# A change to a kernel

A Trainium2 kernel in raw Bass. Each change is traced through the code before it is run; then its result is given, and at the end why.

## The inputs

From the reference program:

~~~python
D_MODEL = 1024
BATCH = 1
SEQ = 512
DEPTH = 1
MIX_WIDTH = D_MODEL
MOBA_WIDTH = MIX_WIDTH // 2
MOBA_HEAD_DIM = 64
MOBA_HEADS = MOBA_WIDTH // MOBA_HEAD_DIM
MOBA_BLOCK = 256
MOBA_TOPK = 3
QUERY_CHUNK = 128
GDN_WIDTH = MIX_WIDTH - MOBA_WIDTH
GDN_HEAD_DIM = 128
GDN_HEADS = GDN_WIDTH // GDN_HEAD_DIM
GDN_CONV = 4
GDN_CHUNK = 64
IN_SPLITS = (MOBA_WIDTH,) * 4 + (GDN_WIDTH,) * 4 + (GDN_HEADS, GDN_HEADS)
IN_WIDTH = sum(IN_SPLITS)
RMS_EPS = 1e-6
NEG_INF = -1e30
A_HEADS = 4
A_DK = 128
A_DV = 128
A_CHUNK = 64
A_QK_W = A_HEADS * A_DK
A_V_W = A_HEADS * A_DV
B_HEADS = 8
B_KV_GROUPS = 2
B_HPG = B_HEADS // B_KV_GROUPS
B_HEAD_DIM = 64
B_Q_W = B_HEADS * B_HEAD_DIM
B_KV_W = B_KV_GROUPS * B_HEAD_DIM
CMP_LEN = 32
CMP_STRIDE = 16
CMP_HIDDEN = 256
SEL_LEN = 64
SEL_TOPK = 16
WINDOW = 512
Q_BLOCK = 128
FORCE_SCORE = 1e4
NEG = -1e30
ROPE_THETA = 500000.0
ROT_DIM = B_HEAD_DIM // 4
D_FF = 4 * D_MODEL
EPS = 1e-6
N_IN = int(sum(IN_SIZES))
def setup_inputs(seed=0):
    out = dict(first_inputs(seed))
    for name, value in second_inputs(seed + 1).items():
        if name != "x":
            out[name + "_2"] = value
    return out
def setup_inputs(seed=0):
    import zlib
    import numpy as np
    out = dict(_drawn_inputs(seed))
    spreads = {}
    factors = {'norm1_g_2': 5.4,
     'lb_param_2': 2.814,
     'hgrn_norm_g_2': 8.0,
     'cmp_pe_k_2': 8.0,
     'cmp_pe_v_2': 38.128,
     'cmp_w1_k_2': 2.87,
     'cmp_w2_k_2': 2.875,
     'norm2_g_2': 14.184,
     'final_g_2': 7.791}
    for name, (base, spread) in spreads.items():
        noise = np.random.default_rng([zlib.crc32(name.encode()), seed]).standard_normal(out[name].shape)
        drawn = base * np.exp(spread * noise) if base else spread * noise
        out[name] = __import__('jax').numpy.asarray(drawn.astype(out[name].dtype))
    for name, factor in factors.items():
        out[name] = (out[name] * factor).astype(out[name].dtype)
    return out
~~~

## The kernel

This version passes the check below. Parts that the changes do not touch are left out, as marked.

~~~python
from contextlib import ExitStack
import numpy as np
import concourse.bass as bass
from concourse import mybir
F32 = mybir.dt.float32
F32R = mybir.dt.float32r
I32 = mybir.dt.int32
ALU = mybir.AluOpType
ACT = mybir.ActivationFunctionType
AX = mybir.AxisListType.X
P = 128
T = 512
NT = T // P
D = 1024
KD = D // P
# ... lines 16 to 18 left out
H1, DH = 8, 64
HG, DG = 4, 128
N_CMP, CMP_C = 31, 32
# ... lines 22 to 68 left out
CONST_COLS, N_CONST = _columns(
    [("ident", P), ("tri", P), ("ones", P), ("future", P), ("rope_swap", P)]
    + [(f"level{s}", P) for s in LEVELS]
    + [("alibi", T), ("causal", T), ("cmp_hide", NT * CMP_C), ("cmp_keep", NT * CMP_C),
# ... lines 73 to 76 left out
def constant_table():
# ... lines 78 to 87 left out
    for g in (0, DH):
# ... lines 89 to 95 left out
    put("alibi", np.where(dist >= 0, 0.5 * dist, BIG))
# ... lines 97 to 103 left out
    d = np.arange(P) % DH
# ... lines 105 to 112 left out
def two_blocks(nc, units, consts, params, x, w_ba, norm_post, final_g, positions, pe_kv, w1_kv, w2_kv, out):
# ... lines 114 to 116 left out
    def sb(name, shape, dtype, at):
        return nc.alloc_sbuf_tensor_at(name, shape, dtype, offset=base + int(at * KB))
    with ctx:
# ... lines 120 to 122 left out
        R = sb("rstd_row", [P, T], F32, 11.5)
# ... lines 124 to 130 left out
        ht_lo = sb("ht_lo", [P, KD, T], F32R, 80)
        def const(name):
            a, b = CONST_COLS[name]
            return C[:, a:b]
        def param(name, k=0, n=1):
            a = PARAM_COLS[name][0] + k
            return PAR[:, a:a + n]
        ident = const("ident")
        PB = sb("feature_major", [P, 20, T], F32, 96)
        PA = sb("token_major", [P, 3, NT, NC], F32, 136)
        V1, Z1, DZ = PA[:, 0], PA[:, 1], PA[:, 2]
        xn = sb("normalized", [P, NT, D], F32, 160)
        wba = sb("w_ba_sb", [P, KD, 8], F32, 176)
        wba_hi = sb("w_ba_hi", [P, KD, P], F32R, 177)
        wba_lo = sb("w_ba_lo", [P, KD, P], F32R, 181)
        ba_row = sb("ba_row", [P, T], F32, 185)
        conv4 = sb("conv_sum", [P, 4, T], F32, 188)
        diag = sb("rstd_diagonal", [P, T], F32, 204)
        KM = sb("gdn_k_tok", [P, HG, NT, DG], F32, 160)
        VM = sb("gdn_v_tok", [P, HG, NT, DG], F32, 168)
        GO = sb("gdn_out", [P, NT, HG, DG], F32, 112)
        g_names = ("KT", "TG", "IB", "EG", "DEC", "AT", "INT", "QD", "KBG", "KDEC", "VB", "U", "TI", "S")
        G = {n: sb(f"gdn_{n}", [P, HG, DG], F32, 176 + 2 * i) for i, n in enumerate(g_names)}
# ... lines 154 to 160 stand in the diff
        alibi = [sb("alibi_even", [P, T], F32, 176), sb("alibi_odd", [P, T], F32, 200)]
        mixed = sb("mixed", [P, NT, D], F32, 96)
        post_w = sb("norm_post_sb", [P, D], F32, 196)
        acc = [nc.alloc_psum_tensor(f"acc{b}", [P, NC], F32) for b in range(4)]
        aux = [nc.alloc_psum_tensor(f"aux{b}", [P, NC], F32) for b in range(4)]
        consts_in, ident_in, params_in = sem("consts_in"), sem("ident_in"), sem("params_in")
        diag_ready, row_summed, row_ready = sem("diag_ready"), sem("row_summed"), sem("row_ready")
        x_in = [sem(f"x_in{q}") for q in range(4)]
        wait_passed = sem("wait_passed")
        small_in = sem("small_in")
        raw_in = [sem(f"raw_in{j}") for j in range(RING)]
        hi_split = sem("hi_split")
        w_split = sem("w_split")
        unit_used = sem("unit_used")
        acc_ready = [sem(f"acc_ready{b}") for b in range(3)]
        acc_out = [sem(f"acc_out{b}") for b in range(4)]
        dve = sem("dve_step")
        flipped = sem("flipped")
        flip_hi = sem("flip_hi")
        flip_lo = sem("flip_lo")
        stored = sem("stored")
        class Steps:
            def __init__(self, eng, semaphore):
# ... lines 184 to 204 left out
        def weight_piece(pe, unit, j, b, k0, hi, lo, slab, first, last, tokens_out):
# ... lines 206 to 210 left out
            for kk in range(2):
                k = k0 + kk
                cols = slice(b * P, (b + 1) * P)
# ... lines 214 to 260 left out
        def opening_slab(pe, unit, slab, tokens_out, count, chunk_ready, rows):
# ... lines 262 to 271 left out
            pe.wait_ge(diag_ready, rows + 1)
            nc.tensor.matmul(aux[0][:], const("ones"), diag[:], start=True, stop=True).then_inc(row_summed, 1)
# ... lines 274 to 299 left out
        def rstd_row(eng, step, rows):
# ... lines 301 to 305 left out
            eng.wait_ge(row_summed, rows + 1)
            nc.vector.tensor_copy(R[:], aux[0][:]).then_inc(row_ready, 1)
            eng.wait_ge(row_ready, rows + 1)
# ... lines 309 to 317 left out
        nmin, psum_, rs8 = small(0, 16), small(48, 16), small(80, 16)
        q_staged = sem("q_staged")
        scored = sem("scored")
        biased = sem("biased")
        probs = sem("probs_ready")
        probs_flipped = sem("probs_flipped")
        probs_out = sem("probs_out")
        weighed = sem("weighed")
        values_used = sem("values_used")
        STEPS = H1 * NT
        MOBA, SELECTED, WINDOW = 0, STEPS, 2 * STEPS
        class Banks:
            def __init__(self, scores, flips, values, q_st, pr, pt):
                self.scores, self.flips, self.values = scores, flips, values
                self.q_st, self.pr, self.pt, self.ring = q_st, pr, pt, len(scores)
                self.lag = max(1, self.ring - 2)
        def attention_on_tensor(pe, first, steps, B, keys, values, fill):
            def scores(n):
                if n >= steps:
                    return
                t = n % NT
                if n % 8 == 0:
                    pe.wait_ge(q_staged, first // 8 + n // 8 + 1)
# ... lines 341 to 348 stand in the diff
                    pe.wait_ge(probs_out, first + n - len(B.flips) + 1)
                for j in range(n % NT + 1):
                    done = nc.tensor.transpose(B.flips[n % len(B.flips)][:, j * P:(j + 1) * P],
                                               B.pr[:, n % B.ring, j * P:(j + 1) * P], ident)
                done.then_inc(probs_flipped, 1)
            def weigh(n):
                t = n % NT
                pe.wait_ge(probs_out, first + n + 1)
                back = min(n, len(B.values) - 1)
                pe.wait_ge(values_used, first + n - back + 1)
                for j in range(t + 1):
                    done = nc.tensor.matmul(B.values[n % len(B.values)][:, :DH],
                                            B.pt[:, n % 2, j * P:(j + 1) * P],
                                            values(n, j), start=j == 0, stop=j == t)
                done.then_inc(weighed, 1)
            for n in range(B.ring - 1):
                scores(n)
            for n in range(steps):
                scores(n + B.ring - 1)
                fill(n)
                flip(n)
                if n:
                    weigh(n - 1)
            weigh(steps - 1)
        def attention_on_scalar(act, first, steps, B, beside):
            def move(n):
                w = (n % NT + 1) * P
                act.wait_ge(probs_flipped, first + n + 1)
                nc.scalar.activation(B.pt[:, n % 2, :w], B.flips[n % len(B.flips)][:, :w],
                                     ACT.Copy).then_inc(probs_out, 1)
            for n in range(steps + B.lag):
                if n < steps:
# ... lines 381 to 384 left out
                    nc.scalar.activation(B.pr[:, n % B.ring, :w], B.pr[:, n % B.ring, :w], ACT.Exp,
                                         scale=-1.0, bias=nmin[:, m:m + 1],
                                         accum_out=psum_[:, m:m + 1]).then_inc(probs, 1)
                if n >= B.lag:
                    move(n - B.lag)
                beside(n)
        def attention_on_vector(eng, first, steps, B, step, stage, bias, gate, result, beside):
            def staged(pair):
                stage(pair, B.q_st[:, pair % 2]).then_inc(q_staged, 1)
            def negate(n):
                w, m = (n % NT + 1) * P, n % 16
                eng.wait_ge(scored, first + n + 2)
                if n >= B.ring:
                    eng.wait_ge(probs_flipped, first + n - B.ring + 1)
                alone(eng)
                nc.vector.tensor_tensor_reduce(
                    out=B.pr[:, n % B.ring, :w], in0=B.scores[n % B.ring][:, :w], in1=bias(n)[:, T - w:],
                    scale=1.0, scalar=3.0e38, op0=ALU.add, op1=ALU.min,
                    accum_out=nmin[:, m:m + 1]).then_inc(biased, 1)
            def finish(n):
                m = n % 16
                eng.wait_ge(probs, first + n + 1)
                step(nc.vector.reciprocal(rs8[:, m:m + 1], psum_[:, m:m + 1]))
                op = ALU.mult
                if gate is not None:
                    op = ALU.add
                    step(nc.vector.tensor_scalar(rs8[:, m:m + 1], rs8[:, m:m + 1], gate(n), None, ALU.mult))
                eng.wait_ge(weighed, first + n + 1)
                nc.vector.scalar_tensor_tensor(out=result(n), in0=B.values[n % len(B.values)][:, :DH],
                                               scalar=rs8[:, m:m + 1], in1=result(n),
                                               op0=ALU.mult, op1=op).then_inc(values_used, 1)
            staged(0)
            staged(1)
            for n in range(steps + B.ring):
                if n < steps:
                    negate(n)
                    if n % 8 == 2 and 8 < n < steps - 8:
                        staged(n // 8 + 1)
                if n >= B.ring:
                    finish(n - B.ring)
# ... lines 425 to 431 stand in the diff
        on = {n: sem(n) for n in names}
        def as_heads(bank):
            return bank[:].rearrange("p (h t) -> p h t", h=HG)
        def tile_of(buf, first, n):
            return buf[:, first:first + HG, bass.ts(n, P)]
        def heads(column):
            return column.rearrange("p (t h) -> p t h", h=HG)
        def spread(column, n):
            return column.unsqueeze(2).to_broadcast([P, HG, n])
        def each_head(table):
            return table.unsqueeze(1).to_broadcast([P, HG, table.shape[1]])
        moba_banks = Banks([aux[0], aux[1], acc[0], acc[1]], [aux[2], acc[2]], [aux[3], acc[3]], q_st1, pr1, pt1)
        PB2 = sb("feature_major_2", [P, 16, T], F32, 96)
        PA2 = sb("token_major_2", [P, 3, NT, NC], F32, 128)
        VH, AG, VSW = PA2[:, 0], PA2[:, 1], PA2[:, 2]
        YB = sb("y_b", [P, NT, NC], F32, 152)
        OA = sb("hgrn_out", [P, NT, HG, DG], F32, 152)
        hn = ("B", "E", "KD0", "KD1", "KT0", "KT1", "QL0", "QL1", "KL0", "KL1", "KTM", "AM", "SS", "SQ")
        HB = {n: sb(f"hgrn_{n}", [P, T], F32, 160 + 2 * i) for i, n in enumerate(hn)}
        LF = sb("hgrn_log_f", [P, HG, T], F32, 144)
        restart = sb("hgrn_restart", [P, T], F32, 188)
# ... lines 453 to 459 stand in the diff
        w2 = sb("cmp_w2", [P, 2, 2, P], F32, 128)
        hid4 = sb("cmp_hidden_4", [P, 2, 2, 4, CMP_C], F32, 130)
        hid = sb("cmp_hidden", [P, 2, 2, 2, CMP_C], F32, 132)
        pe = sb("cmp_positions", [P, 2, 16], F32, 133)
        kcz = sb("cmp_keys", [P, 2, CMP_C], F32, 133.25)
        sg = sb("branch_gates", [P, NT, N_GATE], F32, 133.5)
        vcz = sb("cmp_values", [P, 2, 4, DH], F32, 134)
        lc = sb("cmp_logits", [P, NT, 8, CMP_C], F32, 184)
        pc = sb("cmp_probs", [P, NT, 8, CMP_C], F32, 188)
        pct = sb("cmp_probs_t", [P, NT, 2, P], F32, 192)
        q_st2 = sb("q_staged_2", [P, 2, T], F32, 168)
        pr2 = sb("probs_2", [P, 2, T], F32, 172)
        pt2 = sb("probs_t_2", [P, 2, T], F32, 176)
# ... lines 473 to 479 stand in the diff
        ff_hi, ff_lo = sb("ff_hi", [P, 16, T], F32R, 96), sb("ff_lo", [P, 16, T], F32R, 128)
        ff_r, ff_s = sb("ff_relu", [P, 4, T], F32, 176), sb("ff_square", [P, 4, T], F32, 184)
        fin_w = sb("final_sb", [P, D], F32, 192)
        c1, c2, h_ss, h_rs = small(16, 4), small(20, 4), small(32, 16), small(48, 16)
        neg_c1, decs = small(28, 4), (small(24, 4), small(12, 4))
        mn16, sm16 = small(64, 16), small(80, 16)
        names2 = ("x2_squares normalized2 lb_in lb_tanh lb_done h_am gate_th h_th h_f h_lf h_b h_exps h_tail h_et "
                 "h_kl h_ktflip h_ktm h_attn h_kv h_states h_o h_oa h_summed rot_ready rot_used roped "
                 "cmp_moved cmp_blocks hid_out hid4_ready cmp_kv cmp_z c_scores c_shift c_exp c_probs "
                 "c_flip c_flip_out c_values c_out sine m_merged mt_hi_s mt_lo_s x3_squares "
                 "normalized3 square_s ffhi_s fflo_s x4_squares final_s trig_in gate_tanh v_scaled g_silu ya_ready hid_zero ").split()
        for n in names2:
            on[n] = sem(n)
        pos_in, fin_in, pe_in, w2_in = sem("pos_in"), sem("fin_in"), sem("pe_in"), sem("w2_in")
        w1_in = [sem(f"w1_in{j}") for j in range(2)]
        w1_used = sem("w1_used")
        CHUNKS = HG_CHUNK
        def chunked(buf):
            return buf[:].rearrange("p (t c s) -> p t c s", c=2, s=CHUNKS)
        ROPED = (12, 13, 14, 8, 9, 10, 11)
        N_ROPED = len(ROPED)
        def rotate(pe, bank, ch):
            nc.tensor.matmul(bank[:], const("rope_swap"), PB2[:, ch], start=True, stop=True)\
                .then_inc(on["rot_ready"], 1)
        def hgrn_head_on_tensor(pe, h, fill):
            KD, KT, QL, KL = (HB[f"{n}{h % 2}"] for n in ("KD", "KT", "QL", "KL"))
# ... lines 506 to 516 left out
            for t in range(NT):
                a, m, z = t * P, t * P + CHUNKS, (t + 1) * P
                qd = PB2[:, h]
# ... lines 520 to 547 left out
        def pe_second(pe):
# ... lines 549 to 589 left out
            for g in range(2):
                for hh in range(2):
                    done = nc.tensor.matmul(aux[3][:, g * DH:(g + 1) * DH], hid4[:, hh, g], w2[:, 1, hh, 0:DH],
# ... lines 593 to 595 left out
            for t in range(NT):
                for c in range(4):
                    o = aux[t // 2][:].rearrange("p (t g c k) -> p t c g k", t=2, g=2, c=4)[:, t % 2, c]
                    done = nc.tensor.matmul(o, PB2[:, 8 + c, t * P:(t + 1) * P], kcz[:], start=True, stop=True)
# ... lines 600 to 603 left out
                pe.wait_ge(on["c_probs"], a + 1)
                for t in range(2):
                    for g in range(2):
                        done = nc.tensor.transpose(aux[2 + a][:, (2 * t + g) * P:(2 * t + g + 1) * P],
                                                   pc[:, 2 * a + t, 4 * g:4 * g + 4], ident)
                done.then_inc(on["c_flip"], 1)
            for t in range(NT):
                pe.wait_ge(on["c_flip_out"], t // 2 + 1)
                if t >= 2:
                    pe.wait_ge(on["c_out"], t - 1)
                for g in range(2):
                    done = nc.tensor.matmul(aux[t % 2][:, g * 256:(g + 1) * 256], pct[:, t, g], vcz[:, g],
                                            start=True, stop=True)
                done.then_inc(on["c_values"], 1)
            pe.wait_ge(on["c_out"], NT)
            gates = [slab_in_pieces(pe, U_GATE + UPS * n, ht_hi, ht_lo, SLAB_GATE + n, False)
                     for n in range(1, GATE_SLABS)]
            halves = [slab_in_pieces(pe, U_BR + 2 * s, ya_hi, ya_lo, SLAB_BR + s, False, units=2) for s in range(2)]
            def branch_fill(n):
                if n < 48:
                    gates[n // 16](1)
                else:
                    halves[(n - 48) // 8](1)
# ... lines 627 to 633 stand in the diff
            with pe.Fori(0, 2) as s:
                weight_slab(pe, s * 2 + (U_BR + 4), yb_hi, yb_lo, s + (SLAB_BR + 2), False, units=2,
                            operand=(flip_lo, FLIP_B))
            weight_slab(pe, U_O2, mt_hi, mt_lo, SLAB_O2, True, operand=(on["mt_lo_s"], 1))
            fill = slab_in_pieces(pe, U_O2 + UPS, mt_hi, mt_lo, SLAB_O2 + 1, True)
            fill(6)
            for k in range(4):
                for t in range(NT):
                    if k == 0:
                        pe.wait_ge(acc_out[t], SLAB_O2 + 1)
                flip_chunk(pe, residual_chunk, k, FLIP3 + k)
            fill(10)
            weight_unit(pe, U_FF, 0, ht_hi, ht_lo, SLAB_FF, False, FLIP3)
            for k in range(4, KD):
                for t in range(NT):
                    if k == 4:
                        pe.wait_ge(acc_out[t], SLAB_O2 + 2)
                flip_chunk(pe, residual_chunk, k, FLIP3 + k)
            for j in range(1, UPS):
                weight_unit(pe, U_FF, j, ht_hi, ht_lo, SLAB_FF, False, FLIP3)
            with pe.Fori(1, FF1_SLABS) as i:
                weight_slab(pe, i * UPS + U_FF, ht_hi, ht_lo, i + SLAB_FF, False)
            for f in range(FF_HALVES):
# ... lines 657 to 663 left out
        def hgrn_exps_on_scalar(act, h):
# ... lines 665 to 667 left out
            nc.scalar.activation(HB["E"][:], HB["B"][:], ACT.Exp).then_inc(on["h_exps"], 1)
            if h >= 2:
                act.wait_ge(on["h_attn"], h - 1)
            nc.scalar.activation(HB[f"KD{h % 2}"][:], HB["B"][:], ACT.Exp, scale=-1.0).then_inc(on["h_exps"], 1)
# ... lines 672 to 683 left out
        def act_second(act):
# ... lines 685 to 693 left out
            nc.scalar.activation(PB2[:, 4:8], PB2[:, 4:8], ACT.Tanh, scale=0.5).then_inc(on["h_th"], 1)
            act.wait_ge(on["h_th"], 1)
            act.wait_ge(on["lb_done"], 1)
            for h in range(HG):
                nc.scalar.activation(LF[:, h], PB2[:, 4 + h], ACT.Ln, scale=c1[:, h:h + 1],
# ... lines 699 to 706 left out
            def move_tokens(kv, ch):
                for g in range(2):
                    src = PB2[g * DH:(g + 1) * DH, ch]
                    act.dma_start(kc2[0:DH, kv, g], src).then_inc(on["cmp_moved"], 16)
                    act.dma_start(kc2[DH:P, kv, g, 0:T - 1], src[:, 1:T]).then_inc(on["cmp_moved"], 16)
            for h in range(HG):
# ... lines 713 to 715 left out
                for b in range(4):
# ... lines 717 to 720 left out
                    else:
                        nc.scalar.activation(PB2[:, h * 4 + (8 + b)], acc[b][:], ACT.Copy).then_inc(acc_out[b], 1)
# ... lines 723 to 736 left out
            for kv in range(2):
# ... lines 738 to 751 left out
                if kv == 0:
                    flip_hi_part(act, ya_hi, 4, FLIP_A, lambda k: param("hgrn_norm"))
            for a in range(2):
                half = slice(2 * a, 2 * a + 2)
                act.wait_ge(on["c_shift"], a + 1)
                nc.scalar.activation(pc[:, half], lc[:, half], ACT.Exp).then_inc(on["c_exp"], 1)
            for a in range(2):
                half = slice(2 * a, 2 * a + 2)
# ... lines 760 to 774 left out
            attention_on_scalar(act, SELECTED, 2 * STEPS, branch_banks, gates_beside)
# ... lines 776 to 802 left out
        def dve_second(eng, step):
# ... lines 804 to 808 left out
            def rotary_tables():
# ... lines 810 to 812 left out
                step(V.tensor_scalar(ang, turns, const("inv_freq"), None, ALU.mult))
# ... lines 814 to 832 left out
            def feature_slab_out(i):
                for b in range(4):
                    wait_bank(eng, b, i + SLAB_B2, i * UPS + (U_B2 + UPS - 1))
                    V.tensor_tensor(PB2[:, i * 4 + b], acc[b][:], R[:], ALU.mult).then_inc(acc_out[b], 1)
# ... lines 837 to 851 left out
            def rotary(bank, n):
# ... lines 853 to 855 left out
                step(V.tensor_tensor(PB2[:, ch], PB2[:, ch], rope[:, 0], ALU.mult))
                eng.wait_ge(on["rot_used"], n + 2)
                V.tensor_tensor(PB2[:, ch], PB2[:, ch], turned, ALU.add).then_inc(on["roped"], 1)
                eng.wait_ge(on["roped"], n + 1)
            def hgrn_gates_on_vector(h):
                B, E, KD, KT, QL, KL = HB["B"], HB["E"], *(HB[f"{n}{h % 2}"] for n in ("KD", "KT", "QL", "KL"))
                q, k, dec = PB2[:, h], PB2[:, 4 + h], decs[h % 2]
# ... lines 863 to 865 left out
                V.tensor_tensor_scan(B[:], restart[:], LF[:, h], 0.0, ALU.mult,
# ... lines 867 to 870 left out
                b8 = B[:].rearrange("p (n s) -> p n s", s=CHUNKS)
# ... lines 872 to 884 left out
                end = slice(CHUNKS - 1, CHUNKS)
# ... lines 886 to 892 left out
            def hgrn_head_on_vector(h):
                one, dec = slice(h, h + 1), decs[h % 2]
# ... lines 895 to 899 left out
                mask = const("tri").bitcast(I32)
# ... lines 901 to 914 left out
                V.tensor_reduce(heads(h_ss)[:, :, one], HB["SQ"][:].rearrange("p (t d) -> p t d", t=NT),
                                AX, ALU.add).then_inc(on["h_summed"], 1)
            hgrn_gates_on_vector(0)
            hgrn_gates_on_vector(1)
            for h in range(HG):
                hgrn_head_on_vector(h)
                if h + 2 < HG:
                    hgrn_gates_on_vector(h + 2)
                if h == 1:
                    eng.wait_ge(on["sine"], 1)
                    for s in range(2):
                        step(V.tensor_tensor(rope[:, s], rope[:, s], R[:], ALU.mult))
                if h == 2:
                    for b in range(4):
                        eng.wait_ge(acc_out[b], SLAB_Q2 + 2)
                    V.tensor_tensor(PB2[:, 15], PB2[:, 15], R[:], ALU.mult).then_inc(on["v_scaled"], 1)
                if h >= 2:
                    for k in range(3):
                        rotary(aux[k], 3 * (h - 2) + k)
            rotary(aux[0], N_ROPED - 1)
            V.memset(hid[:], 0.0).then_inc(on["hid_zero"], 1)
            step(V.memset(kcz[:], 0.0))
# ... lines 937 to 947 stand in the diff
                tokens = kc2[:, kv].rearrange("p g (c l two) -> p l (g c) two", l=8, two=2)[:, :, :, 0]
                for ab in range(2):
                    done = V.tensor_tensor(
                        xc[:, kv, ab].rearrange("p l g c -> p l (g c)"), tokens,
                        pe[:, kv, 8 * ab:8 * ab + 8].unsqueeze(2).to_broadcast([P, 8, 2 * CMP_C]), ALU.add)
                    if ab == 0:
                        step(done)
                done.then_inc(on["cmp_blocks"], 1)
            eng.wait_ge(on["g_silu"], 1)
            for t in range(NT):
                step(V.tensor_tensor(OA[:, t], OA[:, t], spread(h_rs[:, t * HG:(t + 1) * HG], DG), ALU.mult))
                step(V.tensor_tensor(AG[:, t], AG[:, t], OA[:, t].rearrange("p h d -> p (h d)"), ALU.mult))
            V.memset(vcz[:], 0.0).then_inc(on["ya_ready"], 1)
            eng.wait_ge(on["ya_ready"], 1)
            flip_lo_part(eng, ya_hi, ya_lo, 4, FLIP_A, lambda k: param("hgrn_norm"))
            eng.wait_ge(on["hid_out"], 2)
            for hh in range(2):
                done = V.tensor_copy(hid4[:, hh], hid[:, 1, hh].unsqueeze(2).to_broadcast([P, 2, 4, CMP_C]))
                if hh == 0:
                    step(done)
            done.then_inc(on["hid4_ready"], 1)
            eng.wait_ge(on["gate_th"], 1)
            step(V.tensor_scalar(sg[:], sg[:], 0.5, 0.5, ALU.mult, ALU.add))
            eng.wait_ge(on["cmp_kv"], 1)
            for g in range(2):
                rows = slice(g * DH, (g + 1) * DH)
                step(V.tensor_copy(kcz[rows, g], aux[2][rows, g * CMP_C:(g + 1) * CMP_C]))
            for h in range(4):
                rows = slice(h * CMP_C, (h + 1) * CMP_C)
                done = V.tensor_copy(vcz[rows, :, h], aux[3][rows, 0:2 * DH].rearrange("p (g d) -> p g d", g=2))
# ... lines 978 to 980 left out
            def tables_of(name, a):
                table = const(name)[:, 2 * a * CMP_C:2 * (a + 1) * CMP_C].rearrange("p (t c) -> p t c", t=2)
# ... lines 983 to 987 left out
            for a in range(2):
                half = slice(2 * a, 2 * a + 2)
                eng.wait_ge(on["c_scores"], a + 1)
                for t in range(2):
                    step(V.scalar_tensor_tensor(
                        out=lc[:, 2 * a + t], in0=aux[a][:].rearrange("p (t h c) -> p t h c", t=2, h=8)[:, t],
                        scalar=-DH ** -0.5, in1=tables_of("cmp_hide", a)[:, t], op0=ALU.mult, op1=ALU.add))
# ... lines 995 to 997 left out
            for a in range(2):
                half = slice(2 * a, 2 * a + 2)
# ... lines 1000 to 1007 left out
            def scale_gate(n, b, gate, at):
                wait_bank(eng, b, SLAB_GATE + n, U_GATE + UPS * n + UPS - 1)
                V.tensor_tensor(gate[:, at + b], acc[b][:], R[:], ALU.mult).then_inc(acc_out[b], 1)
# ... lines 1011 to 1029 left out
            def branch_gate(n):
                a = branch_head(n) * 3 + 1 + n // STEPS
                return sg[:, n % NT, a:a + 1]
            def branch_result(n):
                a = branch_head(n) * DH
                return YB[:, n % NT, a:a + DH]
            eng.wait_ge(values_used, SELECTED + 1)
            attention_on_vector(eng, SELECTED, 2 * STEPS, branch_banks, step,
                                lambda pair, out: V.tensor_scalar(out, PB2[:, 8 + pair % 4], -DH ** -0.5, None, ALU.mult),
                                lambda n: const("causal"), branch_gate, branch_result, banks_beside)
# ... lines 1040 to 1091 left out
        def sp_rest(sp):
            rows = out.rearrange("(t p) d -> p t d", p=P)
            for t in range(NT):
                sp.wait_ge(on["final_s"], t + 1)
                sp.dma_start(rows[:, t], xn[:, t]).then_inc(stored, 16)
# ... lines 1097 to 1099 left out
        def _(sp):
            rows = x.rearrange("(t p) d -> p t d", p=P)
            def columns_in(q):
                cols = slice(q * 2 * P, (q + 1) * 2 * P)
                sp.dma_start(X[:, :, cols], rows[:, :, cols]).then_inc(x_in[q], 16)
# ... lines 1105 to 1139 left out
        def delta_tile_on_tensor(pe, n, fill):
# ... lines 1141 to 1145 left out
            nc.tensor.matmul(aux[0][:], const("ones"), G["TG"][:], start=True, stop=True)
            nc.tensor.matmul(aux[1][:], const("ones"), G["IB"][:], start=True, stop=True).then_inc(on["row_sums"], 1)
# ... lines 1148 to 1150 left out
            per_head(aux[3], lambda h: G["KT"][:, h],
                     lambda h: PB[:, h, bass.ts(n, P)]).then_inc(on["qk_ready"], 1)
# ... lines 1153 to 1191 left out
        def _(pe):
            for count in (*acc_ready, scored):
# ... lines 1194 to 1208 left out
            fill(2)
            pe.wait_ge(on["ba_row_out"], 1)
            for t in range(NT):
                done = nc.tensor.transpose(aux[3][:, t * 8:(t + 1) * 8], ba_row[0:8, t * P:(t + 1) * P],
                                           ident[0:8, 0:8])
            done.then_inc(on["ba_flipped"], 1)
            for n in range(12):
                fill(1)
                pe.wait_ge(on["conv_silu"], n + 2)
                if n >= 2:
                    pe.wait_ge(on["g_copy"], n - 1)
                for t in range(NT):
                    done = nc.tensor.transpose(aux[n % 2][:, t * P:(t + 1) * P],
                                               PB[:, n, t * P:(t + 1) * P], ident)
                done.then_inc(on["g_flip"], 1)
            pe.wait_ge(on["gate_sums"], 1)
            nc.tensor.matmul(aux[2][:, 0:16], const("tri"), gcol, start=True, stop=True)
            nc.tensor.matmul(aux[2][:, 16:32], const("ones"), gcol, start=True,
                             stop=True).then_inc(on["gate_cols"], 1)
            fill(2)
            pe.wait_ge(on["gate_done"], 1)
            for by_token in (False, True):
# ... lines 1231 to 1240 stand in the diff
            flip_on_tensor(pe, lambda t, k: PA[:, 1 + k // 4, t, (k % 4) * P:(k % 4 + 1) * P], KD, FLIP_MIXED)
            with pe.Fori(0, O1_SLABS) as i:
                weight_slab(pe, i * UPS + U_O1, ht_hi, ht_lo, i + SLAB_O1, True, operand=(flip_lo, FLIP_MIXED))
            pe_second(pe)
        def delta_tile_on_scalar(act, n):
            act.wait_ge(on["row_sums"], n + 1)
            nc.scalar.activation(G["EG"][:], aux[0][:], ACT.Exp).then_inc(on["e_ready"], 1)
            act.wait_ge(on["dec_in"], n + 1)
            nc.scalar.activation(G["DEC"][:], G["DEC"][:], ACT.Exp).then_inc(on["dec_ready"], 1)
            act.wait_ge(on["t0"], n + 1)
            nc.scalar.activation(G["TI"][:], aux[0][:], ACT.Copy).then_inc(on["t0_out"], 1)
            for m in range(6):
                act.wait_ge(on["x_ready"], n * 6 + m + 1)
                nc.scalar.activation(G["XS"][:], aux[1][:], ACT.Copy).then_inc(on["x_out"], 1)
            act.wait_ge(on["wt_ready"], n + 1)
            nc.scalar.activation(G["WN"][:], aux[0][:], ACT.Copy, scale=-1.0).then_inc(on["wn_out"], 1)
            act.wait_ge(on["vn_ready"], n + 1)
            nc.scalar.activation(G["VN"][:], aux[1][:], ACT.Copy).then_inc(on["vn_out"], 1)
        @block.scalar
        def _(act):
            for count in (*acc_out, on["conv_silu"]):
                act.sem_inc(count, 1)
# ... lines 1263 to 1269 left out
            with act.Fori(0, D1_SLABS) as i:
                for b in range(4):
                    act.wait_ge(on["conv_done"], i * 4 + (b + 1))
                    alone(act)
                    nc.scalar.activation(PB[:, i * 4 + b], conv4[:, b], ACT.Silu).then_inc(on["conv_silu"], 1)
# ... lines 1275 to 1282 left out
            nc.scalar.activation(t32[:, 16:32], t32[:, 0:16], ACT.Ln, bias=1.0).then_inc(on["sp_log"], 1)
            for n in range(12):
                act.wait_ge(on["g_flip"], n + 1)
                if n < 8:
                    act.wait_ge(on["g_reduced"], n + 1)
                if n < 4:
                    nc.scalar.activation(sq[:], aux[n % 2][:], ACT.Square).then_inc(on["g_copy"], 1)
                elif n < 8:
                    nc.scalar.activation(sq[:], aux[n % 2][:], ACT.Square).then_inc(on["g_square"], 1)
                    nc.scalar.activation(KM[:, n - 4], aux[n % 2][:], ACT.Copy).then_inc(on["g_copy"], 1)
                else:
                    nc.scalar.activation(VM[:, n - 8], aux[n % 2][:], ACT.Copy).then_inc(on["g_copy"], 1)
# ... lines 1295 to 1302 left out
            for by_token in (False, True):
                with act.Fori(2 * by_token, 2 * by_token + 2) as n:
                    delta_tile_on_scalar(act, n)
                    for b in range(4):
# ... lines 1307 to 1310 left out
                        else:
                            nc.scalar.activation(PB[:, n * 4 + (12 + b)], acc[b][:], ACT.Copy).then_inc(acc_out[b], 1)
# ... lines 1313 to 1319 left out
            attention_on_scalar(act, MOBA, STEPS, moba_banks, lambda n: None)
# ... lines 1321 to 1329 left out
        def _(eng):
            step = Steps(eng, dve)
            for count in (values_used, on["g_reduced"], on["o_out"], on["rot_used"], on["h_summed"],
# ... lines 1333 to 1352 left out
            for i in step.loop(3, 12):
                for b in range(4):
                    wait_bank(eng, b, i + SLAB_D1, i * UPS + (U_D1 + UPS - 1))
                    V.tensor_tensor(PB[:, i * 4 + b], acc[b][:], R[:], ALU.mult).then_inc(acc_out[b], 1)
                for b in range(4):
                    eng.wait_ge(acc_out[b], i + (SLAB_D1 + 1))
                    if b == 0:
                        eng.wait_ge(on["conv_silu"], i * 4 + 1)
                    src = PB[:, i * 4 + b]
# ... lines 1362 to 1367 left out
                    V.scalar_tensor_tensor(out=conv4[:, b, 3:], in0=src[:, :T - 3], scalar=taps[:, 0:1],
                                           in1=conv4[:, b, 3:], op0=ALU.mult,
                                           op1=ALU.add).then_inc(on["conv_done"], 1)
# ... lines 1371 to 1378 left out
            eng.wait_ge(on["sp_log"], 1)
# ... lines 1380 to 1383 left out
            V.scalar_tensor_tensor(out=heads(gcol), in0=heads(gcol), scalar=-1.0,
                                   in1=nega.unsqueeze(1).to_broadcast([P, NT, HG]), op0=ALU.mult,
                                   op1=ALU.mult).then_inc(on["gate_sums"], 1)
            def prepare_tile(n):
                four = bass.ts(n, HG)
                step(V.tensor_tensor(G["TG"][:], each_head(const("tri")), spread(gcol[:, four], P), ALU.mult))
                step(V.tensor_copy(G["KT"][:], tile_of(PB, 4, n)))
# ... lines 1391 to 1393 left out
            for n in range(8):
                eng.wait_ge(on["g_copy"] if n < 4 else on["g_square"], n + 1 if n < 4 else n - 3)
                V.tensor_reduce(sums[:, n // 4, :, n % 4], sq[:], AX, ALU.add).then_inc(on["g_reduced"], 1)
            eng.wait_ge(on["g_reduced"], 9)
# ... lines 1398 to 1402 left out
            eng.wait_ge(on["g_copy"], 12)
# ... lines 1404 to 1412 left out
            def delta_tile_on_vector(n, beside, after_solved, last):
# ... lines 1414 to 1418 left out
                V.tensor_tensor(G["DEC"][:], G["DEC"][:], each_head(const("future")),
                                ALU.add).then_inc(on["dec_in"], 1)
                step(V.tensor_tensor(G["QD"][:], tile_of(PB, 0, n), G["EG"][:], ALU.mult))
# ... lines 1422 to 1425 left out
                step(V.tensor_tensor(G["MA0"][:], G["AT"][:], each_head(const("level1")), ALU.mult))
                V.tensor_tensor(G["U"][:], each_head(ident), G["MA0"][:], ALU.subtract).then_inc(on["u0"], 1)
                def mask_level(m):
                    V.tensor_tensor(G[f"MA{(m + 1) % 2}"][:], G["AT"][:], each_head(const(f"level{LEVELS[m + 1]}")),
# ... lines 1430 to 1435 left out
                for m in range(5):
                    eng.wait_ge(on["tx_ready"], n * 11 + 2 * m + 1)
                    V.tensor_tensor(G["TI"][:], G["TI"][:], as_heads(aux[2]), ALU.subtract).then_inc(on["merged"], 1)
                    eng.wait_ge(on["tx_ready"], n * 11 + 2 * m + 2)
                    V.tensor_tensor(G["U"][:], G["U"][:], as_heads(aux[3]), ALU.subtract).then_inc(on["merged"], 1)
                    if m < 4:
                        mask_level(m + 2)
                    if m == 0:
                        step(V.tensor_tensor(G["KBG"][:], KM[:, :, n], spread(c_kbg[:, four], DG), ALU.mult))
                    if m == 1:
                        step(V.tensor_tensor(G["KDEC"][:], KM[:, :, n], spread(c_kdec[:, four], DG), ALU.mult))
                    if m == 2:
                        step(V.tensor_tensor(G["VB"][:], VM[:, :, n], spread(beta[:, four], DG), ALU.mult))
                    beside(m)
                eng.wait_ge(on["tx_ready"], n * 11 + 11)
                V.tensor_tensor(G["U"][:], G["U"][:], as_heads(aux[3]), ALU.subtract).then_inc(on["solved"], 1)
                after_solved(n)
                eng.wait_ge(on["o_ready"], n + 1)
                if not last:
                    step(V.tensor_tensor(G["S"][:], G["S"][:], spread(egl[:, four], DG), ALU.mult))
                    step(V.tensor_tensor(G["S"][:], G["S"][:], as_heads(aux[3]), ALU.add))
                V.tensor_tensor(GO[:, n], as_heads(aux[2]), spread(c_rq[:, four], DG),
# ... lines 1458 to 1480 stand in the diff
                    return
                t = n // 8
                if n % 8 == 1:
                    step(V.tensor_tensor(GO[:, t], GO[:, t], spread(go_rs[:, t * HG:(t + 1) * HG], DG), ALU.mult))
                if n % 8 == 5:
                    V.tensor_tensor(DZ[:, t], DZ[:, t], GO[:, t].rearrange("p h d -> p (h d)"),
                                    ALU.mult).then_inc(on["go_done"], 1)
                if n % NT == NT - 1:
                    bias = alibi[n // NT % 2]
                    eng.wait_ge(biased, MOBA + n + 1)
                    step(V.tensor_scalar(bias[:], bias[:], 0.25, None, ALU.mult))
            attention_on_vector(eng, MOBA, STEPS, moba_banks, step,
                                lambda pair, out: V.scalar_tensor_tensor(out=out, in0=PB[:, 12 + pair], scalar=-DH ** -0.5,
                                                                         in1=R[:], op0=ALU.mult, op1=ALU.mult),
                                lambda n: alibi[n // NT % 2], None,
                                lambda n: Z1[:, n % NT, n // NT * DH:(n // NT + 1) * DH], beside)
            flip_lo_part(eng, ht_hi, ht_lo, KD, FLIP_MIXED, lambda k: param("gdn_norm") if k >= 4 else 1.0)
            eng.wait_ge(post_in, 16)
            for n in range(O1_SLABS):
                cols = slice(n * NC, (n + 1) * NC)
                for b in range(4):
                    eng.wait_ge(on["mixed_squares"], 4 * n + b + 1)
                    V.tensor_tensor(mixed[:, b, cols], acc[b][:], post_w[:, cols], ALU.mult)\
# ... lines 1504 to 1518 left out
def kernel(**inputs):
# ... lines 1520 to 1523 left out
    q2 = w2[:, 2048:2560].reshape(D, 2, 4, DH).transpose(0, 2, 1, 3).reshape(D, NC)
# ... lines 1525 to 1536 left out
    for f in range(FF_HALVES):
        half = slice(f * FF // 2, (f + 1) * FF // 2)
# ... lines 1539 to 1555 left out
    w2c = np.stack([a["cmp_w2_k_2"][0], a["cmp_w2_v_2"][0]]).reshape(2, 2, P, DH).transpose(2, 0, 1, 3)
# ... lines 1557 to 1577 left out
~~~

## The check

Each version is built for the chip and then run in the instruction-level simulator with its race detector on. The run must end, and the outputs must be finite and agree with the reference within bounds. A version can fail by a data race, a semaphore race, a deadlock, NaN or inf, wrong values, a read of memory that it has not written, or a refusal by the build. The simulator fills memory that was never written with NaN and refuses most reads of bytes that still belong to an earlier tile. The race detector takes semaphore waits and drains, with what follows from them, as order. Queue order serves between TensorE's matmuls and transposes, except in the row-tile case below; on another engine it does not order a compute instruction's write after an earlier compute instruction's read, whatever the distance. It also counts as data races, when nothing orders them, two engines on one PSUM bank and 32-partition quadrant, reads included; two matmuls from different row tiles of one tiling mode into one bank and quadrant; and two Pool instructions in which different Q7 cores both read or both write the same 16 partitions, the cores being counted from each operand's start partition. A wait on an engine's compute instruction covers its earlier compute instructions. Most reads of SBUF or PSUM bytes last written under another tensor's name are refused, padding included.

## Change 1, to the kernel above

~~~diff
--- before.py
+++ after.py
@@ -154,7 +154,7 @@
         sq = sb("gdn_squares", [P, NT, DG], F32, 204)
         G["VN"] = sb("gdn_new_values", [P, HG, DG], F32, 204)
         G["MA0"], G["MA1"], G["XS"], G["WN"] = G["TG"], G["IB"], G["EG"], G["DEC"]
-        kz = sb("k_padded", [P, 4, 2, T], F32, 96)
+        keys1 = sb("keys_scaled", [P, 4, T], F32, 96)
         q_st1 = sb("q_staged", [P, 2, T], F32, 192)
         pr1 = sb("probs", [P, 4, T], F32, 180)
         pt1 = sb("probs_t", [P, 2, T], F32, 188)
@@ -341,8 +341,9 @@
                 if n >= B.ring:
                     pe.wait_ge(biased, first + n - B.ring + 1)
                 w = (t + 1) * P
-                nc.tensor.matmul(B.scores[n % B.ring][:, :w], B.q_st[:, n // 8 % 2, t * P:(t + 1) * P],
-                                 keys(n)[:, :w], start=True, stop=True).then_inc(scored, 1)
+                rows = slice(n // NT % 2 * DH, n // NT % 2 * DH + DH)
+                nc.tensor.matmul(B.scores[n % B.ring][:, :w], B.q_st[rows, n // 8 % 2, t * P:(t + 1) * P],
+                                 keys(n)[rows, :w], start=True, stop=True).then_inc(scored, 1)
             def flip(n):
                 pe.wait_ge(probs, first + n + 1)
                 if n >= len(B.flips):
@@ -425,7 +426,7 @@
                 beside(n)
         post_in = sem("post_in")
         names = ("x_squares normalized ba_split ba_product ba_row_out ba_flipped ba_tanh ba_in ba_exps "
-                 "sp_log conv_done conv_silu k_padded g_flip g_copy g_square g_reduced gate_sums "
+                 "sp_log conv_done conv_silu keys_ready g_flip g_copy g_square g_reduced gate_sums "
                  "gate_cols gate_exps gate_done tg_ready row_sums qk_ready e_ready dec_in dec_ready u0 "
                  "t0 t0_out masked merged x_ready x_out tx_ready solved wt_ready wn_out vn_ready vn_out "
                  "o_ready o_out o_square z_silu mixed_squares post_done go_done ").split()
@@ -453,7 +454,6 @@
         rope = sb("rope_tables", [P, 2, T], F32, 190)
         rope_t = sb("rope_temp", [P, 2, T], F32, 194)
         pos = sb("positions_sb", [P, T], I32, 202)
-        kz2 = sb("k_padded_2", [P, 2, 2, T], F32, 160)
         kc2 = sb("cmp_tokens", [P, 2, 2, T], F32, 198)
         xc = sb("cmp_blocks", [P, 2, 2, 8, 2, CMP_C], F32, 176)
         w1 = sb("cmp_w1", [P, 2, 8, 256], F32, 96)
@@ -473,7 +473,7 @@
         branch_banks = Banks([aux[0], aux[1]], [aux[2]], [aux[3]], q_st2, pr2, pt2)
         gate_a = sb("gate_tanh_a", [P, 8, T], F32, 96)
         gate_b = sb("gate_tanh_b", [P, 8, T], F32, 180)
-        ya_hi, ya_lo = sb("ya_hi", [P, 4, T], F32R, 120), sb("ya_lo", [P, 4, T], F32R, 196)
+        ya_hi, ya_lo = sb("ya_hi", [P, 4, T], F32R, 160), sb("ya_lo", [P, 4, T], F32R, 196)
         yb_hi, yb_lo = sb("yb_hi", [P, 4, T], F32R, 112), sb("yb_lo", [P, 4, T], F32R, 160)
         mt_hi, mt_lo = sb("mt_hi", [P, KD, T], F32R, 128), sb("mt_lo", [P, KD, T], F32R, 144)
         TM = sb("merged_b", [P, 2, T], F32, 168)
@@ -627,7 +627,7 @@
             def branch_values(n, j):
                 a = n // STEPS * P + n // NT % 2 * DH
                 return VSW[:, j, a:a + DH]
-            attention_on_tensor(pe, SELECTED, 2 * STEPS, branch_banks, lambda n: kz2[:, n // STEPS, n // NT % 2],
+            attention_on_tensor(pe, SELECTED, 2 * STEPS, branch_banks, lambda n: PB2[:, 13 + n // STEPS],
                                 branch_values, branch_fill)
             pe.wait_ge(values_used, WINDOW + STEPS + 1)
             flip_on_tensor(pe, lambda t, k: YB[:, t, k * P:(k + 1) * P], 4, FLIP_B)
@@ -937,11 +937,6 @@
             eng.wait_ge(on["h_summed"], HG + 1)
             step(V.tensor_scalar(h_ss, h_ss, 1.0 / DG, EPS, ALU.mult, ALU.add))
             rsqrt(step, h_ss, h_rs, t32[:, 0:16])
-            step(V.memset(kz2[:], 0.0))
-            for s in range(2):
-                for g in range(2):
-                    rows = slice(g * DH, (g + 1) * DH)
-                    step(V.tensor_copy(kz2[rows, s, g], PB2[rows, 13 + s]))
             eng.wait_ge(pe_in, 16)
             eng.wait_ge(on["cmp_moved"], 16 * 8)
             for kv in range(2):
@@ -1231,10 +1226,10 @@
                 with pe.Fori(2 * by_token, 2 * by_token + 2) as n:
                     fill = slab_in_pieces(pe, n * UPS + U_Q1, ht_hi, ht_lo, n + SLAB_Q1, by_token)
                     delta_tile_on_tensor(pe, n, fill)
-            pe.wait_ge(on["k_padded"], 1)
+            pe.wait_ge(on["keys_ready"], 1)
             for b in range(4):
                 pe.wait_ge(acc_out[b], SLAB_O1)
-            attention_on_tensor(pe, MOBA, STEPS, moba_banks, lambda n: kz[:, n // 8, n // NT % 2],
+            attention_on_tensor(pe, MOBA, STEPS, moba_banks, lambda n: keys1[:, n // 8],
                                 lambda n, j: V1[:, j, n // NT * DH:(n // NT + 1) * DH], lambda n: None)
             pe.wait_ge(on["go_done"], NT)
             pe.wait_ge(values_used, MOBA + STEPS + 1)
@@ -1458,23 +1453,20 @@
                                 ALU.mult).then_inc(on["o_out"], 1)
                 eng.wait_ge(on["o_square"], n + 1)
                 step(V.tensor_reduce(go_ss[:, four], G["AT"][:], AX, ALU.add))
-            def pad_keys(m):
+            def scale_keys(m):
                 if m < 4:
-                    step(V.memset(kz[:, m], 0.0))
-                    for h in range(2):
-                        rows = slice(h * DH, (h + 1) * DH)
-                        step(V.tensor_tensor(kz[rows, m, h], PB[rows, 16 + m], R[rows], ALU.mult))
+                    step(V.tensor_tensor(keys1[:, m], PB[:, 16 + m], R[:], ALU.mult))
             for n in step.loop(NT - 1, 15):
                 delta_tile_on_vector(n, lambda m: None, lambda n: prepare_tile(n + 1), False)
             for b in range(4):
                 eng.wait_ge(acc_out[b], SLAB_Q1 + 2)
             def make_alibi(n):
                 step(V.tensor_copy(alibi[0][:], const("alibi")))
-                V.tensor_scalar(alibi[1][:], const("alibi"), 0.5, None, ALU.mult).then_inc(on["k_padded"], 1)
-            delta_tile_on_vector(NT - 1, pad_keys, make_alibi, True)
+                V.tensor_scalar(alibi[1][:], const("alibi"), 0.5, None, ALU.mult).then_inc(on["keys_ready"], 1)
+            delta_tile_on_vector(NT - 1, scale_keys, make_alibi, True)
             step(V.tensor_scalar(go_ss, go_ss, 1.0 / DG, EPS, ALU.mult, ALU.add))
             rsqrt(step, go_ss, go_rs, t32[:, 0:16])
-            eng.wait_ge(on["k_padded"], 1)
+            eng.wait_ge(on["keys_ready"], 1)
             eng.wait_ge(on["z_silu"], 1)
             def beside(n):
                 if n >= STEPS:
~~~

### Trace

1. The hunks, in order.
- `kz` [P,4,2,T] at 96 (16 KiB) becomes `keys1` [P,4,T] at 96 (8 KiB, 96..104).
- `scores(n)` slices `q_st` and the keys to 64 partitions, 0..63 or 64..127, chosen by `n // NT % 2`. It writes the score banks and increments `scored`.
- Semaphore `k_padded` is renamed `keys_ready`.
- `kz2` (160..168) is deleted.
- `ya_hi` moves from 120..128 to 160..168.
- The branch keys become `PB2[:, 13 + n // STEPS]`.
- The memset and four copies into `kz2` leave DVE.
- The tensor side waits on `keys_ready` and reads `keys1[:, n // 8]`.
- `pad_keys` becomes `scale_keys`, one multiply per m, and the increment and the wait are renamed.

2. Is each row slice the right head? In MOBA, the old code filled `kz[rows, m, h]` with rows h*64..h*64+63 of `PB[rows, 16 + m]` times R, and zero elsewhere. Step n used pair n//8 and half n//NT%2. With NT=4: n=0..3 gives rows 0..63, n=4..7 gives rows 64..127, n=13 gives pair 1 rows 64..127, and n=31 gives pair 3 rows 64..127. The contraction over 128 rows had 64 zero terms, and the new one omits them. `keys1[:, n // 8]` runs 0..3, inside the shape. The sum is the same.

3. In the branches `kz2[rows, s, g]` held rows g of `PB2[rows, 13 + s]`. The query chunk is `PB2[:, 8 + pair % 4]`, and `q2` is transposed from (2,4) to (4,2), so group 0 lies on rows 0..63 and group 1 on rows 64..127. Step n=0 takes chunk 13 rows 0..63, n=31 takes chunk 13 rows 64..127, n=32 takes chunk 14 rows 0..63, and n=63 takes chunk 14 rows 64..127. n//STEPS is 0 or 1. The values agree with the old ones.

4. Are the operands legal? Both operands of each matmul start at the same partition, 0 or 64, and span 64. The Trainium skill's TensorE page takes the row tile from the operands' start partitions and names 0/32/64/96 as starts. Output is 128 partitions by w ≤ 512 fp32, one bank. Both operands are F32. The products of hi/lo weights are untouched.

5. Can two row tiles meet in one bank? MOBA's ring is 4, so step 4 (rows 64..127) writes the bank of step 0 (rows 0..63). Queue order does not serve across row tiles. Step 4 first does `pe.wait_ge(biased, first + n - B.ring + 1)`, value 1, and step 0's `negate` increments `biased` only after `eng.wait_ge(scored, first + n + 2)`, value 2. `scored` is primed once in `for count in (*acc_ready, scored)`, so 2 means step 0 finished. In the branches the ring is 2: step 4 waits 32+3=35, which is step 2 consumed. Step 63 waits for step 61. Each same-bank pair is separated by a DVE read.

6. Steps 3 and 4 sit in different row tiles and different banks, and both increment `scored`. Could the count be met by step 4 before step 3? The TensorE page states that matmuls start and complete in program order, row-tiled packs included, and that an increment on the last is sound. The waits remain exact. This is the least familiar point, though the completion order covers it.

7. Restaging q: at n=10, `staged(2)` overwrites `q_st[:, 0]`, read by steps 0..7. `negate(10)` has waited for `scored` 12, meaning steps 0..10. In-order completion covers both row halves. At n=18, `staged(3)` overwrites half 1, read by steps 8..15, after step 18 is scored. Closed.

8. `keys1` bytes: 96..104 are PB chunks 0..3, the delta q chunks. The writes occur in `beside(m)`, m=0..3, of tile 3, behind the `tx_ready` waits. The tensor engine's read of `PB[:, h, ...]` comes before them in `qk_ready`, and DVE's own read for `QD` is a `step`. The old memset wrote the same bytes at the same place, and nothing now reads 104..112 as keys. Sources PB 16..19 lie at 128..136, completed before `eng.wait_ge(acc_out[b], SLAB_Q1 + 2)`. All 128 partitions and 512 columns are written under the name `keys1` before `make_alibi` increments `keys_ready`, and PE waits for 1. One increment, no priming needed.

9. PB2 chunks 13 and 14 occupy 122..124 and 124..126. They now have to survive until step 63 of the branches. Which tensors cover those bytes? The old `ya_hi` (120..128) did, and has moved. `w1` and `gate_a` stop at 112, `yb_hi` is 112..120, and `w2` starts at 128. `ff_hi` (96..128) and `mixed` belong to later or earlier phases. Nothing printed writes 122..126 during the attention.

10. Who wrote those chunks, and is PE ordered after it? `rotary` ends with `then_inc(on["roped"], 1)` and a DVE wait; chunks 13 and 14 are entries 1 and 2 of `ROPED`. PE's first score waits on `q_staged`, incremented by a later DVE instruction, which covers the rope writes. The bytes are read under the name PB2 that wrote them.

11. `ya_hi` at 160..168 lies over HB B, E, KD0, KD1 and later over `yb_lo`. Its first writer is ACT in `flip_hi_part(act, ya_hi, 4, FLIP_A, ...)`. That follows PE flips of AG, and AG depends on the DVE step loop before `ya_ready`, itself behind `on["h_summed"], HG + 1`. Could ACT's own earlier read of B be unordered with this write? `h_exps` follows that read, and DVE uses E for the head before `h_summed`. The chain from ACT's read to DVE to PE's flip to ACT closes it. PE's KD reads precede its flips. The exact waits in the flip helper are left out, but the flipped data needs them.

12. During attention, fills 48..55 and 56..63 read `ya_hi` through `halves[(n - 48) // 8](1)`. Units hold two k-chunks (`for kk in range(2)`), so two units by four banks is 8 pieces, and the slab ends exactly at fill 63. `kz2` held 160..168 through this whole period, so no other tensor used it: `q_st2` starts at 168 and YB ends at 160.

13. Does `yb_lo` overwrite `ya_hi` too early? It is written by flips with FLIP_B, which PE issues after `pe.wait_ge(values_used, WINDOW + STEPS + 1)`, after fill 63. A wait on those transposes covers the earlier `ya_hi` reads. `mt_lo` is 144..160 and does not touch it.

14. Removed DVE block: the `kz2` steps stood between `rsqrt` and `eng.wait_ge(pe_in, 16)`. They carried no waits beyond their own. The `xc` writes (176..192) cover old HB bytes, `restart` and rope tables; PE and DVE reads of those lie before `h_summed` and the last `roped` wait, and `step(V.tensor_scalar(h_ss...))` follows. Ordering does not rest on the removed copies.

15. Weighing: the arithmetic is equal, memory shrinks, and no name is left dangling in printed lines. The riskiest new access is the score matmul alternating row tiles in a reused bank, closed by the `biased` wait. Next is the new place of `ya_hi`, closed by the flip chain and by `kz2` having held those bytes. Unseen helper lines leave a small doubt. The forecast is a pass.

Verdict before the run: it passes the check (chance of passing: 87 in 100).

### Result

The version passed the check. It also gave the right result on a Trainium2 chip.

## Why change 1 passed

A near version read memory that it had not written, or went out of bounds:

~~~text
RuntimeError: Attempt to read data for sbuf tensor feature_major_2_95 (id: 52) accessed memory that's potentially conflicting with
  - ya_hi_136 (line 118, 
~~~

From that version to this one:

~~~diff
--- before.py
+++ after.py
@@ -474,5 +474,5 @@
         gate_a = sb("gate_tanh_a", [P, 8, T], F32, 96)
         gate_b = sb("gate_tanh_b", [P, 8, T], F32, 180)
-        ya_hi, ya_lo = sb("ya_hi", [P, 4, T], F32R, 120), sb("ya_lo", [P, 4, T], F32R, 196)
+        ya_hi, ya_lo = sb("ya_hi", [P, 4, T], F32R, 160), sb("ya_lo", [P, 4, T], F32R, 196)
         yb_hi, yb_lo = sb("yb_hi", [P, 4, T], F32R, 112), sb("yb_lo", [P, 4, T], F32R, 160)
         mt_hi, mt_lo = sb("mt_hi", [P, KD, T], F32R, 128), sb("mt_lo", [P, KD, T], F32R, 144)
~~~

The weak point is the keys' lifetime. The padded copies in `kz2` are gone, so the score matmuls read `PB2[:, 13 + n // STEPS]` throughout both branch passes. `PB2` starts at 96 with 2 KiB per chunk, so chunks 13 and 14 occupy 122..126. The old `ya_hi` at 120 spans 120..128. It is filled by `flip_hi_part(act, ya_hi, 4, FLIP_A, ...)`, before the branch scores run. That was harmless while the keys had already been copied to `kz2`.

The line that keeps it right is `ya_hi, ya_lo = sb("ya_hi", [P, 4, T], F32R, 160), ...`: 160..168 are exactly the 8 KiB that `kz2` gave up. `q_st2` starts at 168, and `yb_lo` takes 160 only after the branches.

The near version differs in that offset alone. Its message names a read of `feature_major_2` (`PB2`) conflicting with `ya_hi`: bytes last written under another name, a rule stated by the check. The reader is likely a branch score matmul, since the message does not name the instruction.

The 64-row slices keep the same sums. Within one `attention_on_tensor` call, different row tiles reuse a score bank only behind `pe.wait_ge(biased, first + n - B.ring + 1)`.

The trace in hindsight. The forecast was right. Steps 9, 11 and 12 decided it: chunks 13 and 14 stay clear, and `ya_hi` inherits the bytes of `kz2`. Step 14 is false: "The `xc` writes (176..192) cover old HB bytes, `restart` and rope tables". The shape [P, 2, 2, 8, 2, CMP_C] is 2048 fp32, 8 KiB, so 176..184: KL0, KL1, KTM and AM only; `restart` starts at 188 and `rope` at 190. Step 4's "products of hi/lo weights" rests on left-out lines. Steps 11 and 12 partly guess at the unprinted flip and slab helpers. The pass settles those ordering doubts for the simulator. The chip's right result is separate evidence that the row-sliced matmuls give the right values there.

To carry over. When a change drops a private copy and reads the source buffer directly, extend the source's lifetime to the last new read. Check by byte range every fixed-offset tensor written in that span, here `ya_hi` against `PB2` chunks 13 and 14.
